# A change to a kernel

A Trainium2 kernel in raw Bass. Each change is traced through the code before it is run; then its result is given, and at the end why.

## The inputs

From the reference program:

~~~python
D_MODEL = 1024
BATCH = 1
SEQ = 128
DEPTH = 4
DEC_BATCH = 1
DEC_SEQ = 256
PAST_LEN = 128
GRID_W = 64
N_MIXERS = 4
N_LAYERS_POOL = (DEPTH + 3) // 4
N_LAYERS_SSD = (DEPTH + 2) // 4
N_LAYERS_CONV = (DEPTH + 1) // 4
N_LAYERS_ATTN = DEPTH // 4
N_MOD = 6
EPS = 1e-6
POOL_WINDOWS = (2, 4, 8, 16)
POOL_GROUP = D_MODEL // len(POOL_WINDOWS)
SSD_D_INNER = 2 * D_MODEL
SSD_HEAD_DIM = 64
SSD_HEADS = SSD_D_INNER // SSD_HEAD_DIM
SSD_GROUPS = 8
SSD_STATE = 128
SSD_CONV = 3
SSD_CHUNK = 128
SSD_GN = SSD_GROUPS * SSD_STATE
SSD_CONV_DIM = SSD_D_INNER + 2 * SSD_GN
SSD_IN_DIM = SSD_D_INNER + SSD_CONV_DIM + 2 * SSD_HEADS
CONF_KERNEL = 31
ATTN_HEADS = 8
ATTN_KV_HEADS = 2
ATTN_HEAD_DIM = 128
ROPE_THETA = 10000.0
Q_BLOCK = 128
FFN_DIM = 2816
FFN_CONV = 3
kernel_name = 'hybrid_diffusion_prefix_trunk_step'
~~~

The reference program's inputs, by name, type and shape:

~~~text
x_prompt: float32 [1, 128, 1024]
x_sample: float32 [1, 256, 1024]
state_ssd: float32 [1, 1, 2, 32, 64, 128]
cache_k: float32 [1, 1, 128, 2, 128]
cache_v: float32 [1, 1, 128, 2, 128]
c: float32 [1, 1024]
c_ctx: float32 [1024]
w_mod: float32 [4, 1024, 6144]
b_mod: float32 [4, 6144]
norm_g: float32 [4, 4, 1024]
pool_w: float32 [1, 4, 256, 256]
pool_scale: float32 [1, 1024]
ssd_w_in: float32 [1, 1024, 6208]
ssd_conv_w: float32 [1, 3, 4096]
ssd_conv_b: float32 [1, 4096]
ssd_dt_bias: float32 [1, 2, 32]
ssd_a_log: float32 [1, 2, 32]
ssd_d: float32 [1, 2, 32]
ssd_norm_g: float32 [1, 2048]
ssd_w_out: float32 [1, 2048, 1024]
conf_w_in: float32 [1, 1024, 2048]
conf_b_in: float32 [1, 2048]
conf_dw: float32 [1, 31, 1024]
conf_dw_b: float32 [1, 1024]
conf_ln_g: float32 [1, 1024]
conf_ln_b: float32 [1, 1024]
conf_w_out: float32 [1, 1024, 1024]
conf_b_out: float32 [1, 1024]
attn_w_qkv: float32 [1, 1024, 1536]
attn_q_g: float32 [1, 128]
attn_k_g: float32 [1, 128]
attn_w_o: float32 [1, 1024, 1024]
ffn_w_in: float32 [4, 1024, 5632]
ffn_dw: float32 [4, 3, 5632]
ffn_dw_b: float32 [4, 5632]
ffn_w_out: float32 [4, 2816, 1024]
~~~

## The kernel

This version passes the check below. Parts that the changes do not touch are left out, as marked.

~~~python
from contextlib import ExitStack
import numpy as np
import concourse.bass as bass
from concourse import mybir
F32 = mybir.dt.float32
F32R = mybir.dt.float32r
BF16 = mybir.dt.bfloat16
ALU = mybir.AluOpType
ACT = mybir.ActivationFunctionType
AX = mybir.AxisListType
P = 128
D = 1024
KD = D // P
CTX, LAT = 128, 256
LAT0 = CTX + 1
COLS = CTX + 1 + LAT + 1
AT = [0, LAT0, LAT0 + P]
# ... lines 18 to 25 left out
WINDOWS = (2, 4, 8, 16)
REACHED = P + max(WINDOWS) // 2
POOL_W = LAT0 + 2 * REACHED
POOL_LAT = [(LAT0, LAT0), (LAT0 + REACHED, COLS - REACHED)]
POOL_DEPTH = 4
# ... lines 31 to 39 left out
SCAN_SLOTS = SCAN_LAG + 1
C_SLOTS = 3
# ... lines 42 to 52 left out
QUARTER = 4
LANES = P // QUARTER
TAP_GROUPS = -(-TAPS31 // QUARTER)
# ... lines 56 to 62 left out
CONVOLVED_AT = [at - REACH for at in CGAP_AT]
LN_AT = [CONVOLVED_AT[0], CONVOLVED_AT[1], CONVOLVED_AT[1] + P]
LN_ORDER = [0, 1, *range(CONV_DVE, KD - 1), 2]
C_TAPS = CONV_DVE * TAPS31
C_BIN = C_TAPS + CONV_PE * QUARTER * TAP_GROUPS
C_DWB, C_LNG, C_LNB, C_ALL = (C_BIN + k * KD for k in (2, 3, 4, 5))
AH, AKV, AD = 8, 2, 128
REP = AH // AKV
PAST = 128
# ... lines 72 to 77 left out
SLOTS = 4
WIDE = 1024
# ... lines 80 to 82 left out
SHIFT0, SCALE0, GATE0, SHIFT1, SCALE1, GATE1 = range(6)
MOD_ORDER = [[SCALE0, SHIFT0, GATE0, SCALE1, SHIFT1, GATE1]] + [
    [SCALE0, SHIFT0, GATE0, SHIFT1, SCALE1, GATE1]] * (DEPTH - 1)
MOD_PIECES = 4
# ... lines 87 to 92 stand in the diff
MOD_SLOTS = 9
MOD_BYTES = 8 * D
MOD_BANK_COLS = 256
class Linear:
# ... lines 97 to 112 left out
        s.n0, s.conv0 = n, conv
# ... lines 114 to 121 left out
def mod_plan():
    total = 6 * DEPTH
    phases = [list(range(START_VECTORS))]
    while phases[-1][-1] + 1 < total:
        first = phases[-1][-1] + 1
        phases.append(list(range(first, min(first + END_VECTORS, total))))
    slot, uses, before, last, count = [], [], [], {}, {}
# ... lines 129 to 140 left out
def build_trunk(nc, a, out):
    lin, order, owner, dve_at = plan()
    phases, mod_slot, mod_uses, mod_before = mod_plan()
    chunks = len(owner)
    with ExitStack() as ctx:
        def sb(name, shape, dt=F32, stack=ctx):
            return stack.enter_context(nc.sbuf_tensor(name, shape, dt))
        def sem(name):
            return ctx.enter_context(nc.semaphore(name))
# ... lines 150 to 152 left out
        h_hi = sb("h_hi", [P, KD, COLS], F32R)
        with ExitStack() as part:
            under_h_lo = sb("under_h_lo", [P, KD, COLS], F32, part)
        h_lo = sb("h_lo", [P, KD, COLS], F32R)
# ... lines 157 to 166 left out
        w_hi = sb("w_hi", [P, SLOTS, WIDE], F32R)
        w_lo = sb("w_lo", [P, SLOTS, WIDE], F32R)
# ... lines 169 to 271 left out
        pool_sums = flat_wk[:, 0:len(WINDOWS) * COLS].rearrange("p (g n) -> p g n", g=len(WINDOWS))
        pooled_v = [flat_stage[:, k * 512:k * 512 + COLS] for k in range(POOL_DEPTH)]
# ... lines 274 to 282 left out
        state1 = [[under_h_lo[:, 2 * k + d, AT[1]:AT[1] + GW] for d in range(2)] for k in range(2)]
# ... lines 284 to 289 left out
        ln_inv = flat_stage[:, 512:515]
        pair = [ctx.enter_context(nc.psum_tensor(f"pair{i}", [P, 1024], F32)) for i in range(4)]
        def bank(i):
            return pair[i // 2][:, i % 2 * 512:(i % 2 + 1) * 512]
# ... lines 294 to 300 stand in the diff
            return h_rows[:, 0, :] if (t, c) == (0, 2) else wk[:, event(t, c) % 2, :]
# ... lines 302 to 308 stand in the diff
        cond_loaded = sem("cond_loaded")
        x_loaded = sem("x_loaded")
        vectors_loaded = sem("vectors_loaded")
        pool_loaded = sem("pool_loaded")
# ... lines 313 to 319 left out
        w_used = sem("w_used")
        mod_loaded = [sem(f"mod_loaded{i}") for i in range(MOD_SLOTS)]
        mod_used = sem("mod_used")
        mod_read = sem("mod_read")
        mod_done = sem("mod_done")
        coef_ready = sem("coef_ready")
# ... lines 326 to 331 left out
        sums_copied = sem("sums_copied")
        gate_spread = sem("gate_spread")
        gate_copied = sem("gate_copied")
        pooled_scaled = sem("pooled_scaled")
# ... lines 336 to 338 left out
        out_done = sem("out_done")
# ... lines 340 to 355 left out
        pooled_lo = sem("pooled_lo")
# ... lines 357 to 455 left out
        def stage_free(engine, e):
            if e >= 2:
                t, c = divmod(e - 2, 3)
                engine.wait_ge(h_lo_pool, lows_on_pool(t))
# ... lines 460 to 466 stand in the diff
        def tile_there(engine, m):
            if m >= CONV_DVE:
                engine.wait_ge(pe_conv, m - CONV_DVE + 1)
# ... lines 470 to 479 left out
        def wait_out(engine, t, c):
            if c < 2:
                engine.wait_ge(out_done, 2 * t + c + 1)
            else:
                engine.wait_ge(w_used, lin[OUT[t]].n0 + lin[OUT[t]].chunks)
# ... lines 485 to 500 left out
                    yield h, c, 3 * h + c
        def first_piece(n):
            return MOD_PIECES * phases[n][0]
# ... lines 504 to 511 stand in the diff
            if s < 2:
                return mod_raw[:, s, :]
            if n <= 1:
                return mod_more[:, s - 2, :]
            if n == 3:
                tile, at = mod_y[s - 2]
                return tile[:, at, :]
# ... lines 519 to 533 left out
        def _(sp):
            done = [0]
            def load_mod(p):
                if mod_before[p] is not None:
                    sp.wait_ge(mod_used, mod_before[p] + 1)
                i, j = divmod(p, MOD_PIECES)
                l = i // 6
                sp.dma_start(mod_tile(p), a["w_mod"][l, MOD_ORDER[l][i % 6], j]).then_inc(mod_loaded[mod_slot[p]], 16)
            def load_to(n):
                while done[0] < n:
                    m = done[0]
                    s = owner[m]
                    if m >= SLOTS:
                        sp.wait_ge(w_low_pool, m - SLOTS + 1)
                        sp.wait_ge(w_low_dve, dve_at[m - SLOTS])
                    sp.dma_start(raw[:, m % SLOTS, 0:s.width], a[s.name][m - s.n0]).then_inc(w_loaded[m % SLOTS], 16)
                    done[0] += 1
# ... lines 551 to 569 left out
            load_to(2)
            for p in range(2 * MOD_PIECES, 3 * MOD_PIECES):
                load_mod(p)
            sp.dma_start(rowc[:, :], a["pool_scale"].broadcast_to([P, D])).then_inc(pool_scale_loaded, 16)
            for p in range(3 * MOD_PIECES, MOD_PIECES * START_VECTORS):
                load_mod(p)
            load_to(4)
            load_ends(0, *range(MOD_PIECES))
            for to, name in ((taps, "taps"), (ssd_taps, "ssd_taps"), (dt_rows, "dt_rows"), (ssd_cols, "ssd_cols")):
                sp.dma_start(to[tuple(slice(None) for _ in to.shape)], a[name]).then_inc(tables_loaded, 16)
            load_to(lin["ffn_in0"].n0 + SLOTS)
            load_ends(0, MOD_PIECES, MOD_PIECES + 1)
            def scan_traffic():
                for g in range(GROUPS):
# ... lines 584 to 586 left out
                    else:
                        sp.wait_ge(h_lo_dve, lows_on_dve(1, 2))
                        sp.wait_ge(mod_used, end_pieces(1)[-1] + 1)
# ... lines 590 to 598 left out
            def g_read(i):
                return (MOD_BYTES * (i + 1) - 1) // (8 * COLS)
            for n, s in enumerate(order[1:], 1):
                if s.name.startswith("ffn_in"):
# ... lines 603 to 609 stand in the diff
                        load_ends(t, 0, 1)
                        load_to(s.n0 + 13)
                    load_gate(t)
                    load_to(s.n0 + s.chunks)
                    if t == 1:
                        load_ends(t, 0, 1)
                elif s.name.startswith("ffn_out"):
                    l = int(s.name[-1])
                    t = 2 * l + 1
                    for k in range(s.chunks):
                        load_to(s.n0 + k + 1)
                        if t < 7:
# ... lines 622 to 624 left out
                            for i in range(6):
                                if k == min(g_read(i) + 7, KF - 1):
                                    sp.wait_ge(w_used, s.n0 + g_read(i) + 1)
                                    load_ends(t, 2 + i)
                    if t < 7:
                        load_to(order[n + 1].n0 + SLOTS)
                        load_ends(t, *range(MOD_SLOTS, 12))
                elif s.name == "ssd_out":
                    load_to(s.n0 + SLOTS)
# ... lines 634 to 636 left out
                    load_to(s.n0 + 13)
                    sp.wait_ge(w_used, s.n0 + 6)
                    load_ends(2, 2, 7)
                    load_to(s.n0 + s.chunks)
                    sp.wait_ge(y_lo_ready, KI)
                    load_ends(2, 4, 5, 6)
                    sp.wait_ge(w_used, s.n0 + 11)
# ... lines 644 to 690 left out
        def _(pool):
            done = [0]
            def low_to(n):
                while done[0] < min(n, chunks):
                    m = done[0]
                    w = low_split(owner[m])
                    pool.wait_ge(w_rounded, m + 1)
                    pool.tensor_tensor(w_lo[:, m % SLOTS, 0:w], raw[:, m % SLOTS, 0:w],
                                       w_hi[:, m % SLOTS, 0:w].bitcast(F32), ALU.subtract).then_inc(w_low_pool, 1)
                    done[0] += 1
            def unit_low(t, c):
                e, cols = event(t, c), slice(AT[c], AT[c] + P)
# ... lines 703 to 757 left out
            def conf_pool():
                n0 = lin["conf_in"].n0
                wait_out(pool, 3, 2)
                pool.wait_ge(mod_used, end_pieces(3)[-1] + 1)
# ... lines 762 to 782 left out
            def rope_pool():
                n0 = lin["qk"].n0
                pool.wait_ge(attn_loaded, 32)
                for i, t in enumerate(QK_ORDER):
                    low_to(n0 + i + 5)
                    pool.wait_ge(qk_normed, i + 1)
                    to = q_turned[:, t, :] if t < AH else k_all[:, t - AH, PAST:]
# ... lines 790 to 812 left out
        def _(act):
            done = [0]
            def round_to(n):
                while done[0] < min(n, chunks):
                    m = done[0]
                    w = owner[m].width
                    act.wait_ge(w_loaded[m % SLOTS], 16 * (m // SLOTS + 1))
                    if m >= SLOTS:
                        act.wait_ge(w_used, m - SLOTS + 1)
                    act.activation(w_hi[:, m % SLOTS, 0:w], raw[:, m % SLOTS, 0:w], ACT.Copy).then_inc(w_rounded, 1)
                    done[0] += 1
# ... lines 824 to 827 left out
            def first(t, c):
                i = squares(t, c, 0)
                if t == 0:
                    act.wait_ge(pre_ready, c + 1)
                    act.activation(junk[:, :], sum_of(t, c), ACT.Square,
                                   accum_out=ssq[:, i:i + 1]).then_inc(ssq_ready, 1)
                elif t == 2:
                    act.wait_ge(ssd_inv_ready, 1)
                    wait_out(act, t, c)
                    act.activation(junk[:, :], pair[c][:, :], ACT.Square, scale=ssd_inv[:, c:c + 1],
                                   accum_out=ssq[:, i:i + 1]).then_inc(ssq_ready, 1)
                else:
                    wait_out(act, t, c)
                    act.activation(junk[:, :], pair[c][:, :], ACT.Square,
                                   accum_out=ssq[:, i:i + 1]).then_inc(ssq_ready, 1)
                root(i)
            def second(t, c):
                i = squares(t, c, 1)
                act.wait_ge(x_ready, event(t, c) + 1)
                act.activation(junk[:, :], x[:, c, :], ACT.Square, accum_out=ssq[:, i:i + 1]).then_inc(ssq_ready, 1)
                root(i)
            def unit_stage(t, c):
                e, s = event(t, c), STREAM[c]
                l, part = (t + 1) // 2, 2 * ((t + 1) % 2)
                turned_to = turned_pair(t, c)
                act.wait_ge(unit_turned, 2 * e + 1)
                act.wait_ge(coef_ready, 4 * l + part + 1)
                act.wait_ge(mod_done, vector_done(l, SHIFT1 if part else SHIFT0))
                stage_free(act, e)
                for k in range(4):
                    ins = act.activation(stage[:, e % 2, k, :], turned_to[:, k * P:(k + 1) * P], ACT.Identity,
                                         scale=coef[:, l % 2, part, s, k:k + 1],
                                         bias=modc[:, l % 2, SHIFT1 if part else SHIFT0, s, k:k + 1])
                ins.then_inc(stage_act, 1)
            def unit_high(t, c):
                e, cols = event(t, c), slice(AT[c], AT[c] + P)
                act.wait_ge(stage_act, e + 1)
                if c < 2:
                    act.wait_ge(stage_dve, e + 1)
                    act.activation(h_hi[:, :, cols], stage[:, e % 2, :, :], ACT.Copy).then_inc(h_hi_ready, 1)
                else:
                    for half in range(2):
                        ks = slice(4 * half, 4 * half + 4)
                        if half:
                            act.wait_ge(stage_dve, e + 1)
                        act.activation(h_hi[:, ks, cols], stage[:, e % 2, ks, :], ACT.Copy).then_inc(h_hi_ready, 1)
            def gate_copy(s):
                act.wait_ge(gate_spread, s + 1)
                act.activation(gb[:, s, :], pair[3][:, :], ACT.Copy).then_inc(gate_copied, 1)
# ... lines 877 to 889 stand in the diff
                unit_high(0, 1)
                unit_stage(0, 2)
                unit_high(0, 2)
                round_to(n + 4)
            def transition(t, n):
                first(t, 0)
                second(t, 0)
                first(t, 1)
                unit_stage(t, 0)
                second(t, 1)
                unit_high(t, 0)
                first(t, 2)
                unit_stage(t, 1)
                second(t, 2)
                unit_high(t, 1)
                round_to(n + 1)
                unit_stage(t, 2)
                unit_high(t, 2)
                round_to(n + 4)
# ... lines 909 to 916 left out
            def ffn_in(l):
                s = lin[f"ffn_in{l}"]
                p0 = l * PAIRS
                for j in range(FFN_TILES):
                    c, pr = s.conv0 + j, j // 2
                    if j % 2 == 0 and j:
                        act.wait_ge(gate_ready, p0 + pr)
                        act.activation(g_hi[:, pr - 1, :], gate[:, (pr - 1) % 2, :], ACT.Copy).then_inc(g_hi_ready, 1)
# ... lines 925 to 931 stand in the diff
                        act.wait_ge(conv_done, c)
                        act.activation(sil[:, pr % 2, :], acc[:, (j - 1) % 4, :], ACT.Silu).then_inc(sil_ready, 1)
                act.wait_ge(gate_ready, p0 + PAIRS)
                act.activation(g_hi[:, PAIRS - 1, :], gate[:, (PAIRS - 1) % 2, :], ACT.Copy).then_inc(g_hi_ready, 1)
            def ssd_conv():
                s = lin["ssd_conv"]
                for j in range(CONV_TILES):
                    act.wait_ge(w_used, s.n0 + j + 1)
# ... lines 940 to 943 left out
                    round_to(s.n0 + j + 5)
# ... lines 945 to 949 left out
            def z_evac(m):
                s = lin["ssd_z"]
                act.wait_ge(w_used, s.n0 + m + 1)
                act.activation(zt[:, m, :], z_bank(m)[:, 0:COLS], ACT.Silu).then_inc(evac, 1)
                round_to(s.n0 + m + 5)
            def dt_prepare():
                act.activation(rowc[:, 960:1024], dt_rows[:, 1, :], ACT.Exp).then_inc(dt_act, 1)
                act.wait_ge(w_used, lin["ssd_dt"].n0 + 1)
                act.activation(dt_columns, bank(7)[0:NDT, 0:COLS], ACT.Copy).then_inc(evac, 1)
                round_to(lin["ssd_dt"].n0 + 5)
# ... lines 960 to 974 left out
            def scan_act():
                for g, c, u, v in steps():
                    if c:
                        if v >= C_SLOTS:
                            act.wait_ge(s_y, latent_step(v - C_SLOTS) + 1)
                        for d in range(2):
                            act.wait_ge(s_cum, 2 * u + d + 1)
                            to, exponent = c_scaled[v % C_SLOTS], seg_bank(u, d)
                            if to is None:
                                to, exponent = c_split[:, 2 * d:2 * d + 2, :], exponent.rearrange("p (k n) -> p k n", k=2)
                            else:
                                to = to[:, d, :]
                            act.activation(to, exponent, ACT.Exp).then_inc(s_cexp, 1)
                    for d in range(2):
# ... lines 989 to 991 left out
                        to = decay[u % SCAN_SLOTS][:, d, :]
# ... lines 993 to 1011 left out
            def conf_mix():
# ... lines 1013 to 1026 left out
                for m in range(2 * KD):
# ... lines 1028 to 1030 left out
                    act.wait_ge(w_used, s.n0 + m + 1)
# ... lines 1032 to 1072 left out
            def qk_mix():
                s = lin["qk"]
                for i in range(QK + 1):
                    if i < QK:
                        t = QK_ORDER[i]
                        act.wait_ge(w_used, s.n0 + i + 1)
# ... lines 1079 to 1092 left out
                for c in range(3):
                    if c < 2:
                        act.wait_ge(v_done, c + 1)
                    else:
                        act.wait_ge(w_used, lin["v"].n0 + 2)
                    act.activation(v_rows[:, c, :], bank(c)[:, 0:AKV * AD], ACT.Copy).then_inc(v_copied, 1)
                round_to(lin["attn_out"].n0 + SLOTS)
            def attn_act():
                for u in range(3 * AH + 3):
# ... lines 1102 to 1117 left out
                    if u >= 3:
# ... lines 1119 to 1121 left out
                        act.activation(h_hi[:, h, AT[c]:AT[c] + P], bank(4 + b % 2)[:, 0:P], ACT.Copy).then_inc(att_hi, 1)
# ... lines 1123 to 1129 left out
                root(c)
            act.wait_ge(coef_ready, 1)
            for k in range(KD + 2):
                if k < KD:
# ... lines 1134 to 1141 stand in the diff
                    ins.then_inc(pooled_scaled, 1)
                if k >= 2:
                    act.wait_ge(pooled_shifted, k - 1)
                    act.activation(h_hi[:, k - 2, :], pooled_v[(k - 2) % POOL_DEPTH], ACT.Copy).then_inc(pooled_hi, 1)
            transition0(lin["ffn_in0"].n0)
            act.wait_ge(tables_loaded, 64)
            for l in range(DEPTH):
# ... lines 1149 to 1154 left out
                if l == 2:
                    conf_mix()
                    round_to(lin["conf_out"].n0 + KD)
                    transition(4, lin["ffn_in2"].n0)
                if l == 3:
                    qk_mix()
                    attn_act()
                    round_to(lin["attn_out"].n0 + KD)
# ... lines 1163 to 1166 left out
                round_to(lin[f"ffn_out{l}"].n0 + KF)
                if l + 1 < DEPTH:
                    transition(2 * l + 1, lin[["ssd_conv", "conf_in", "qk"][l]].n0)
                    if l == 1:
                        act.wait_ge(mod_used, end_pieces(3)[-1] + 1)
                        act.dma_start(conf_tab[:, :], a["conf_tab"]).then_inc(conf_loaded, 16)
                    if l == 2:
                        act.wait_ge(mod_used, end_pieces(5)[-1] + 1)
# ... lines 1175 to 1180 left out
        def _(vec):
# ... lines 1182 to 1184 left out
            def low_to(n):
                while done[0] < min(n, chunks):
                    m = done[0]
                    s = owner[m]
                    w0, w1 = low_split(s), s.width
                    if w0 < w1:
                        vec.wait_ge(w_rounded, m + 1)
                        vec.tensor_tensor(w_lo[:, m % SLOTS, w0:w1], raw[:, m % SLOTS, w0:w1],
                                          w_hi[:, m % SLOTS, w0:w1].bitcast(F32), ALU.subtract).then_inc(w_low_dve, 1)
                    done[0] += 1
            def mod_vector(i):
                l, v = i // 6, MOD_ORDER[i // 6][i % 6]
                vec.wait_ge(mod_used, MOD_PIECES * (i + 1))
                if i > START_VECTORS + END_VECTORS - 1 and (i - START_VECTORS) % END_VECTORS == 0 and i + 1 < 6 * DEPTH:
                    vec.wait_ge(mod_used, MOD_PIECES * (i + 2))
                vec.transpose(mod_turned[:, i % 2, :, :].rearrange("p t r -> p (t r)"),
                              mod_bank(i)).then_inc(mod_read, 1)
                vec.wait_ge(mod_read, i + 1)
                vec.tensor_tensor(modc[:, l % 2, v, :, :], mod_turned[:, i % 2, :, 0:2].rearrange("p t s -> p s t"),
                                  b_mod[:, l, v, :].unsqueeze(1).broadcast_to([P, 2, KD]), ALU.add).then_inc(mod_done, 1)
            def coefficient(l, part):
                v = [SCALE0, GATE0, SCALE1, GATE1][part]
                gain = gains[:, l, part, :].unsqueeze(1).broadcast_to([P, 2, KD])
                vec.wait_ge(mod_done, vector_done(l, v))
                if part % 2 == 0:
                    vec.scalar_tensor_tensor(out=coef[:, l % 2, part, :, :], in0=modc[:, l % 2, v, :, :], scalar=1.0,
                                             in1=gain, op0=ALU.add, op1=ALU.mult).then_inc(coef_ready, 1)
                else:
                    vec.tensor_tensor(coef[:, l % 2, part, :, :], modc[:, l % 2, v, :, :], gain, ALU.mult
                                      ).then_inc(coef_ready, 1)
# ... lines 1215 to 1229 left out
            def before_weigh(t, c):
                e = event(t, c)
                wait_out(vec, t, c)
                if e > 2 and last_unit(e - 2):
                    vec.wait_ge(unit_turned, 2 * (e - 2) + 2)
                vec.wait_ge(pool_scale_loaded, 16)
                vec.tensor_tensor(sum_of(t, c), pair[c][:, :], rowc[:, :], ALU.mult).then_inc(pre_ready, 1)
            def weigh(t, c):
                e, s = event(t, c), STREAM[c]
                to = sum_of(t, c)
                src = pair[c][:, :]
                if t == 0:
                    vec.wait_ge(pre_ready, c + 1)
                    src = to
                else:
                    wait_out(vec, t, c)
                    if e >= 2 and last_unit(e - 2):
                        vec.wait_ge(unit_turned, 2 * (e - 2) + 2)
                if t:
                    vec.wait_ge(gb_loaded, 16 * t)
                else:
                    vec.wait_ge(gate_copied, s + 1)
                vec.wait_ge(ssq_ready, squares(t, c, 0) + 1)
                vec.tensor_tensor(to, src, gb[:, s, :], ALU.mult).then_inc(weighed, 1)
            def residual(t, c):
                e, i = event(t, c), squares(t, c, 0)
                invert(i)
                if t == 2:
                    ch.did(vec.tensor_tensor(inv[:, i:i + 1], inv[:, i:i + 1], ssd_inv[:, c:c + 1], ALU.mult))
                    ch.wait()
                vec.wait_ge(weighed, e + 1)
                vec.scalar_tensor_tensor(out=x[:, c, :], in0=sum_of(t, c), scalar=inv[:, i:i + 1], in1=x[:, c, :],
                                         op0=ALU.mult, op1=ALU.add).then_inc(x_ready, 1)
            def unit(t, c):
                e, i = event(t, c), squares(t, c, 1)
                invert(i)
                vec.wait_ge(x_ready, e + 1)
                if e == 2:
                    vec.wait_ge(unit_turned, 2)
                vec.tensor_scalar(wk[:, e % 2, :], x[:, c, :], inv[:, i:i + 1], None, ALU.mult).then_inc(unit_ready, 1)
            def unit_stage(t, c):
                e, s = event(t, c), STREAM[c]
                l, part = (t + 1) // 2, 2 * ((t + 1) % 2)
                turned_to = turned_pair(t, c)
                vec.wait_ge(unit_turned, 2 * e + 2)
                vec.wait_ge(coef_ready, 4 * l + part + 1)
                vec.wait_ge(mod_done, vector_done(l, SHIFT1 if part else SHIFT0))
                stage_free(vec, e)
                for k in range(4, KD):
                    ins = vec.tensor_scalar(stage[:, e % 2, k, :], turned_to[:, k * P:(k + 1) * P],
                                            coef[:, l % 2, part, s, k:k + 1],
                                            modc[:, l % 2, SHIFT1 if part else SHIFT0, s, k:k + 1], ALU.mult, ALU.add)
                ins.then_inc(stage_dve, 1)
            def unit_low(t, c):
                e, cols = event(t, c), slice(AT[c], AT[c] + P)
                for half in range(2) if c == 2 else (1,):
                    ks = slice(0, KD) if c == 1 else slice(4 * half, 4 * half + 4)
                    vec.wait_ge(h_hi_ready, highs_made(t, c, half))
                    vec.tensor_tensor(h_lo[:, ks, cols], stage[:, e % 2, ks, :], h_hi[:, ks, cols].bitcast(F32),
                                      ALU.subtract).then_inc(h_lo_dve, 1)
            def transition0(n):
# ... lines 1291 to 1320 stand in the diff
                unit(t, 0)
                weigh(t, 1)
                residual(t, 1)
                unit_stage(t, 0)
                unit(t, 1)
                weigh(t, 2)
                residual(t, 2)
                unit_stage(t, 1)
                unit_low(t, 0)
                unit(t, 2)
                unit_low(t, 1)
                unit_stage(t, 2)
                low_to(n + 1)
                unit_low(t, 2)
                low_to(n + 4)
                end_vectors(t)
            def ffn_in(l):
                s = lin[f"ffn_in{l}"]
                p0 = l * PAIRS
                for j in range(FFN_TILES):
# ... lines 1341 to 1346 left out
                        vec.wait_ge(g_hi_ready, p0 + pr)
                        vec.tensor_tensor(g_lo[:, pr - 1, :], gate[:, (pr - 1) % 2, :], g_hi[:, pr - 1, :].bitcast(F32),
                                          ALU.subtract).then_inc(g_lo_ready, 1)
                    vec.wait_ge(tap_first, c + 1)
# ... lines 1351 to 1356 stand in the diff
                        mod_vector(phases[1][2])
                        coefficient(1, 0)
                    if j % 2:
# ... lines 1360 to 1366 left out
            def ssd_conv():
                s = lin["ssd_conv"]
                for j in range(CONV_TILES):
# ... lines 1370 to 1377 left out
                    low_to(s.n0 + j + 5)
                low_to(lin["ssd_z"].n0 + 4)
            def dt_prepare():
# ... lines 1381 to 1436 left out
                for h in range(HPG):
                    for to, rows in ((cum_ctx[:, h, :], cum_rows[:, 0, :]), (cum_lat[:, :, h, :], cum_rows[:, 1:3, :])):
                        vec.tensor_scalar(to, rows.bitcast(F32), head_col[:, h:h + 1], None, ALU.mult).then_inc(s_selected, 1)
# ... lines 1440 to 1512 left out
            def conf_mix():
# ... lines 1514 to 1519 left out
                for k in range(CONV_PE):
                    at = C_TAPS + k * QUARTER * TAP_GROUPS
# ... lines 1522 to 1564 left out
            def qk_mix():
                n0 = lin["qk"].n0
                vec.wait_ge(attn_loaded, 32)
                def rotate(i):
# ... lines 1569 to 1574 left out
                    to = q_turned[:, t, :] if t < AH else k_all[:, t - AH, PAST:]
                    vec.wait_ge(qk_cos, i + 1)
                    vec.wait_ge(qk_sin, i + 1)
                    vec.tensor_tensor(to, to, rot_sin[:, i % 2, :], ALU.add).then_inc(qk_turned, 1)
# ... lines 1579 to 1592 left out
            def attn_dve():
                def o_low(b):
                    h, c = b // 3, b % 3
                    vec.wait_ge(att_hi, b + 1)
                    cols = slice(AT[c], AT[c] + P)
# ... lines 1598 to 1625 left out
            vec.memset(h_hi[:, :, CTX:LAT0].bitcast(F32), 0.0)
            vec.memset(h_hi[:, :, COLS - 1:COLS].bitcast(F32), 0.0)
            vec.memset(h_lo[:, :, CTX:LAT0].bitcast(F32), 0.0)
            vec.memset(h_lo[:, :, COLS - 1:COLS].bitcast(F32), 0.0).then_inc(vec_init, 1)
# ... lines 1630 to 1635 left out
            mod_vector(0)
            coefficient(0, 0)
            vec.wait_ge(sums_made, 1)
            for g in range(len(WINDOWS)):
                vec.tensor_copy(pool_sums[:, g, :], bank((0, 1, 2, 4)[g])[:, 0:COLS]).then_inc(sums_copied, 1)
            mod_vector(1)
# ... lines 1642 to 1649 stand in the diff
                    for s, cols in enumerate((slice(0, LAT0), slice(LAT0, COLS))):
                        ins = vec.scalar_tensor_tensor(out=v[:, cols], in0=pool_sums[:, k // 2, cols],
                                                       scalar=modc[:, 0, SHIFT0, s, k:k + 1], in1=v[:, cols],
                                                       op0=ALU.mult, op1=ALU.add)
# ... lines 1654 to 1657 left out
                if k >= 2:
                    vec.wait_ge(pooled_hi, k - 1)
                    vec.tensor_tensor(h_lo[:, k - 2, :], pooled_v[(k - 2) % POOL_DEPTH], h_hi[:, k - 2, :].bitcast(F32),
                                      ALU.subtract).then_inc(pooled_lo, 1)
            transition0(lin["ffn_in0"].n0)
            vec.wait_ge(tables_loaded, 64)
            for l in range(DEPTH):
# ... lines 1665 to 1670 left out
                if l == 2:
                    conf_mix()
                    low_to(lin["conf_out"].n0 + KD)
                    transition(4, lin["ffn_in2"].n0)
                if l == 3:
                    qk_mix()
                    attn_dve()
                    low_to(lin["attn_out"].n0 + KD)
                    transition(6, lin["ffn_in3"].n0)
                ffn_in(l)
                low_to(lin[f"ffn_out{l}"].n0 + KF)
                if l + 1 < DEPTH:
                    transition(2 * l + 1, lin[["ssd_conv", "conf_in", "qk"][l]].n0)
                else:
                    for c in range(3):
                        weigh(7, c)
                        residual(7, c)
        @block.tensor
        def _(ten):
            def chunk_ready(n):
                ten.wait_ge(w_low_pool, n + 1)
                ten.wait_ge(w_low_dve, dve_at[n])
# ... lines 1693 to 1700 stand in the diff
                to = mod_bank(i)
                for k in range(2):
                    for q in range(4):
                        ins = ten.matmul(to[32 * q:32 * q + 32, :], cond32[:, 2 * j + k, :], w[:, k, :, q, :],
                                         start=j == 0 and k == 0, stop=j == MOD_PIECES - 1 and k == 1,
                                         skip_group_check=True)
                ins.then_inc(mod_used, 1)
# ... lines 1708 to 1711 left out
            def turn_gate(t):
                l, part = t // 2, 1 + 2 * (t % 2)
                ten.wait_ge(coef_ready, 4 * l + part + 1)
# ... lines 1715 to 1725 left out
            def tile(to, n, w, cols, behind=None):
                for k in range(KD):
                    if behind is not None and k == 4:
                        ten.wait_ge(h_lo_dve, lows_on_dve(behind, 2, 1))
                    wh, wl = (v[:, n % SLOTS, k * w:(k + 1) * w] for v in (w_hi, w_lo))
                    ten.matmul(to, wh, h_hi[:, k, cols], start=k == 0, stop=False, skip_group_check=True)
                    ten.matmul(to, wh, h_lo[:, k, cols], start=False, stop=False, skip_group_check=True)
                    ins = ten.matmul(to, wl, h_hi[:, k, cols], start=False, stop=k == KD - 1, skip_group_check=True)
                return ins
            def fill(t, first, last):
                ten.wait_ge(weighed, event(t, 0) + 1)
                for p in end_pieces(t)[first:last]:
                    mod_piece(p)
# ... lines 1739 to 1741 left out
            def in_tile(s, j, t):
                if t == 0 and j == 2:
                    ten.wait_ge(mod_read, START_VECTORS)
                elif t and j in (2, 3):
# ... lines 1746 to 1754 stand in the diff
                for half in range(2):
                    to = bank(2 * c + half)
                    wh, wl = (v[:, n % SLOTS, half * 512:(half + 1) * 512] for v in (w_hi, w_lo))
                    ten.matmul(to, hi[:, k, cols], wh, start=first, stop=False)
                    ten.matmul(to, lo[:, k, cols], wh, start=False, stop=False)
                    ins = ten.matmul(to, hi[:, k, cols], wl, start=False, stop=last)
                return ins
            def out_product(s, t, hi, lo, ready, free, started=False):
                count = s.chunks
                for k in range(count - TAIL):
                    chunk_ready(s.n0 + k)
# ... lines 1766 to 1770 left out
                    ins.then_inc(w_used, 1)
                for c in range(3):
                    for k in range(count - TAIL, count):
                        if c == 0:
                            chunk_ready(s.n0 + k)
                            ready(k)
                        ins = out_part(hi, lo, k, s.n0 + k, c, False, k == count - 1)
                        if c == 2:
                            ins.then_inc(w_used, 1)
                            if k == count - TAIL and t < 7:
                                turn_unit(t, 0)
                    if c < 2:
                        ins.then_inc(out_done, 1)
                if t < 7:
                    fills = FILLS[len(end_pieces(t))]
                    fill(t, 0, fills[0])
# ... lines 1787 to 1799 left out
            def ffn_out(l):
                s = lin[f"ffn_in{l}"]
                def free(c):
                    if l == 0 and c == 2:
                        ten.wait_ge(mod_read, START_VECTORS + END_VECTORS)
# ... lines 1805 to 1809 left out
            def z_tiles(first, last):
                z = lin["ssd_z"]
                for m in range(first, last):
# ... lines 1813 to 1817 left out
                    tile(z_bank(m)[:, 0:COLS], z.n0 + m, P, slice(0, COLS)).then_inc(w_used, 1)
            def dt_prepare():
                dt = lin["ssd_dt"]
                chunk_ready(dt.n0)
                tile(bank(7)[0:NDT, 0:COLS], dt.n0, NDT, slice(0, COLS)).then_inc(w_used, 1)
# ... lines 1823 to 1834 left out
                ten.matmul(bank(5)[:, 192:384], ones[:, :], adt.rearrange("p c h -> p (c h)"),
                           start=True, stop=True, skip_group_check=True).then_inc(dt_pe, 1)
# ... lines 1837 to 1845 left out
            def scan_pe():
# ... lines 1847 to 1872 left out
                def outside_of(u, d):
                    ten.matmul(seg_bank(u, d), ident_r[:, :], outside[:, d, :].unsqueeze(1).broadcast_to([P, HPG, P]),
                               start=False, stop=True, skip_group_check=True).then_inc(s_seg, 1)
# ... lines 1876 to 1886 left out
                for g, c, u, v in steps():
# ... lines 1888 to 1892 left out
                    cols = slice(c0, c0 + P)
# ... lines 1894 to 1900 left out
                    for d in range(2):
# ... lines 1902 to 1905 left out
                        ten.matmul(seg_bank(u, d), group_row[:, col:col + 1].broadcast_to([P, P]),
                                   (cum_lat[:, c - 1, :, :] if c else cum_ctx[:, :, :]).rearrange("p h i -> p (h i)"),
                                   start=True, stop=False,
                                   skip_group_check=True).then_inc(s_cum, 1)
# ... lines 1910 to 1996 left out
            def attn():
# ... lines 1998 to 2025 left out
                for c in range(3):
                    cols = slice(AT[c], AT[c] + P)
                    for k in range(KD):
                        n = v.n0 + k // 4
                        wh, wl = (z[:, n % SLOTS, k % 4 * AKV * AD:(k % 4 + 1) * AKV * AD] for z in (w_hi, w_lo))
# ... lines 2031 to 2033 left out
                        if c == 2 and k % 4 == 3:
                            ins.then_inc(w_used, 1)
# ... lines 2036 to 2094 left out
                out_product(lin["attn_out"], 6, h_hi, h_lo, ready, free)
            def pool_mix():
                for p in range(MOD_PIECES):
                    mod_piece(p)
                ten.wait_ge(pool_loaded, 16)
                def over_rows(to, rows, g):
                    ten.matmul(to[:, 0:LAT0], rows(0), pool_m[:, g, 0:LAT0], start=True, stop=True, skip_group_check=True)
                    for c in (1, 2):
                        at, col = POOL_LAT[c - 1]
                        ins = ten.matmul(to[:, col:col + REACHED], rows(c), pool_m[:, g, at:at + REACHED],
                                         start=c == 1, stop=c == 2, skip_group_check=True)
                    return ins
                def spread_gate(s):
                    for k in range(KD):
                        ins = ten.matmul(pair[3][:, k * P:(k + 1) * P], coef[:, 0, 1, s, k:k + 1].broadcast_to([P, P]),
                                         ident[:, :], start=True, stop=True, skip_group_check=True)
                    ins.then_inc(gate_spread, 1)
                for g in range(len(WINDOWS)):
                    ins = over_rows(bank((0, 1, 2, 4)[g]), lambda c: ones[:, :], g)
# ... lines 2114 to 2170 stand in the diff
            for l in range(DEPTH):
                if l == 1:
                    ssd()
                if l == 2:
# ... lines 2175 to 2188 left out
def pool_matrices():
    m = np.zeros((P, len(WINDOWS), POOL_W), np.float32)
    for g, win in enumerate(WINDOWS):
        for n in (CTX, LAT):
# ... lines 2193 to 2199 left out
            else:
                for i, (at, col) in enumerate(POOL_LAT):
                    m[:, g, at:at + REACHED] = f[i * P:(i + 1) * P, col - LAT0:col - LAT0 + REACHED]
# ... lines 2203 to 2276 left out
~~~

## The check

Each version is built for the chip and then run in the instruction-level simulator with its race detector on. The run must end, and the outputs must be finite and agree with the reference within bounds. A version can fail by a data race, a semaphore race, a deadlock, NaN or inf, wrong values, a read of memory that it has not written, or a refusal by the build. The simulator fills memory that was never written with NaN and refuses most reads of bytes that still belong to an earlier tile.

## Change 1, to the kernel above

~~~diff
--- before.py
+++ after.py
@@ -87,6 +87,8 @@
 START_VECTORS = 5
 START_SLOTS = 9
 SHIFT0_BEHIND = 3
+GATE1_BEFORE = 2
+GATE1_TURNED_BEHIND = 5
 END_VECTORS = 3
 INSIDE_SLOTS = 2
 INSIDE_FIRST = 2
@@ -294,7 +296,7 @@
         ROW_BANK = bank(4)
         def mod_bank(i):
             if i < START_VECTORS + END_VECTORS:
-                return bank((5, 3, 5, 0, 1, 7, 5, 6)[i])[:, 0:MOD_BANK_COLS]
+                return bank((5, 5, 5, 0, 1, 7, 5, 6)[i])[:, 0:MOD_BANK_COLS]
             r = (i - START_VECTORS) % END_VECTORS
             return bank(r // 2)[:, r % 2 * MOD_BANK_COLS:(r % 2 + 1) * MOD_BANK_COLS]
         def sum_of(t, c):
@@ -302,7 +304,7 @@
         def turned_pair(t, c):
             return pair[(3, 1, 2)[c] if t == 0 else 3]
         def pooled_bank(k):
-            return bank((6, 7, 0, 1)[k % POOL_DEPTH])
+            return bank((6, 7, 1, 3)[k % POOL_DEPTH])
         def tile_bank(j):
             return bank((j + 2) % 4)
         consts = sem("consts")
@@ -460,7 +462,7 @@
                 engine.wait_ge(h_lo_dve, lows_on_dve(t, c))
         def squares(t, c, which):
             if t == 0:
-                return 3 + ((0, 2), (1, 3), (4, 5))[c][which]
+                return 3 + ((0, 2), (1, 4), (3, 5))[c][which]
             return 3 + (2 * event(t, c) + which if t < 2 * DEPTH - 1 else 2 * event(t, 0) + c)
         def tap_bank(m):
             return bank((7, 6)[m % 2])[:, 0:CONVOLVED]
@@ -504,8 +506,10 @@
         def end_pieces(t):
             return range(first_piece(t + 1), first_piece(t + 1) + MOD_PIECES * len(phases[t + 1])) if t < 7 else range(0)
         def inside_piece(l, j):
-            i = j - INSIDE_FIRST + MOD_PIECES
-            return end_pieces(0)[i] if l == 0 and MOD_PIECES <= i < len(end_pieces(0)) else None
+            i = j - INSIDE_FIRST + GATE1_BEFORE
+            return end_pieces(0)[i] if l == 0 and GATE1_BEFORE <= i < len(end_pieces(0)) else None
+        def gate_turned_behind(t):
+            return 3 if t else GATE1_TURNED_BEHIND
         def mod_tile(p):
             n = max(m for m in range(len(phases)) if first_piece(m) <= p)
             s = mod_slot[p]
@@ -603,7 +607,7 @@
                     t = 2 * int(s.name[-1]) + 1
                     if t == 1:
                         for i in range(INSIDE_SLOTS, len(end_pieces(0)) - MOD_PIECES):
-                            load_to(s.n0 + INSIDE_FIRST + i + 2)
+                            load_to(s.n0 + INSIDE_FIRST + MOD_PIECES - GATE1_BEFORE + i + 2)
                             load_ends(0, MOD_PIECES + i)
                     else:
                         load_to(s.n0 + 7)
@@ -877,13 +881,13 @@
             def transition0(n):
                 gate_copy(0)
                 first(0, 0)
+                first(0, 1)
                 gate_copy(1)
-                first(0, 1)
                 second(0, 0)
+                first(0, 2)
                 second(0, 1)
-                first(0, 2)
+                second(0, 2)
                 round_to(n + 2)
-                second(0, 2)
                 unit_stage(0, 0)
                 unit_high(0, 0)
                 unit_stage(0, 1)
@@ -925,7 +929,7 @@
                     act.wait_ge(w_used, s.n0 + j + 1)
                     act.activation(acc[:, j % 4, :], tile_bank(j)[:, 0:COLS], ACT.Identity, scale=taps[:, l, j, 1:2],
                                    bias=taps[:, l, j, 3:4]).then_inc(acc_ready, 1)
-                    if j == 3:
+                    if j == gate_turned_behind(l):
                         copy_row(2 * l)
                     round_to(s.n0 + j + 5)
                     if j % 2:
@@ -1134,8 +1138,8 @@
                     act.wait_ge(pooled, k + 1)
                     if k >= POOL_DEPTH:
                         act.wait_ge(pooled_lo, k - POOL_DEPTH + 1)
-                    if k == POOL_DEPTH:
-                        round_to(2)
+                    if k in (POOL_DEPTH, POOL_DEPTH + 2):
+                        round_to(k // 2 - 1)
                     for s, cols in enumerate((slice(0, LAT0), slice(LAT0, COLS))):
                         ins = act.activation(pooled_v[k % POOL_DEPTH][:, cols], pooled_bank(k)[:, cols], ACT.Identity,
                                              scale=coef[:, 0, 0, s, k:k + 1])
@@ -1291,30 +1295,28 @@
                 mod_vector(2)
                 coefficient(0, 1)
                 before_weigh(0, 0)
+                before_weigh(0, 1)
                 weigh(0, 0)
-                before_weigh(0, 1)
                 residual(0, 0)
+                before_weigh(0, 2)
                 weigh(0, 1)
                 residual(0, 1)
                 unit(0, 0)
-                before_weigh(0, 2)
+                weigh(0, 2)
+                residual(0, 2)
                 unit(0, 1)
                 mod_vector(3)
                 coefficient(0, 2)
-                weigh(0, 2)
-                residual(0, 2)
+                unit(0, 2)
                 mod_vector(4)
-                unit(0, 2)
                 unit_stage(0, 0)
                 unit_stage(0, 1)
                 unit_low(0, 0)
+                unit_stage(0, 2)
                 unit_low(0, 1)
-                unit_stage(0, 2)
                 low_to(n + 1)
                 unit_low(0, 2)
                 low_to(n + 4)
-                mod_vector(phases[1][0])
-                coefficient(0, 3)
             def transition(t, n):
                 weigh(t, 0)
                 residual(t, 0)
@@ -1351,6 +1353,9 @@
                     vec.scalar_tensor_tensor(out=acc[:, j % 4, 0:COLS - 1], in0=b[:, 1:COLS], scalar=taps[:, l, j, 2:3],
                                              in1=acc[:, j % 4, 0:COLS - 1], op0=ALU.mult, op1=ALU.add).then_inc(conv_done, 1)
                     low_to(s.n0 + j + 5)
+                    if l == 0 and j == 3:
+                        mod_vector(phases[1][0])
+                        coefficient(0, 3)
                     if l == 0 and j == 7:
                         mod_vector(phases[1][1])
                     if l == 0 and j == 11:
@@ -1642,8 +1647,8 @@
             vec.wait_ge(mod_done, 2)
             vec.wait_ge(sums_copied, len(WINDOWS))
             for k in range(KD + 2):
-                if k == KD:
-                    low_to(2)
+                if k in (POOL_DEPTH + 1, POOL_DEPTH + 3):
+                    low_to(k // 2 - 1)
                 if k < KD:
                     vec.wait_ge(pooled_scaled, k + 1)
                     v = pooled_v[k % POOL_DEPTH]
@@ -1693,8 +1698,8 @@
             def mod_piece(p):
                 i, j = divmod(p, MOD_PIECES)
                 ten.wait_ge(mod_loaded[mod_slot[p]], 16 * mod_uses[p])
-                if j == 0 and i == 2:
-                    ten.wait_ge(mod_read, 1)
+                if j == 0 and i in (1, 2):
+                    ten.wait_ge(mod_read, i)
                 if j == 0 and i in (3, 4):
                     ten.wait_ge(pre_ready, 1)
                 w = mod_tile(p).rearrange("p (k t q c) -> p k t q c", k=2, q=4, c=32)
@@ -1746,9 +1751,9 @@
                     ten.wait_ge(mod_read, phases[t + 1][min(j - 1, len(phases[t + 1]) - 1)] + 1)
                 chunk_ready(s.n0 + j)
                 tile(tile_bank(j)[:, 0:COLS], s.n0 + j, P, slice(0, COLS), t if j == 0 else None).then_inc(w_used, 1)
-                if j == 3:
+                if j == gate_turned_behind(t):
                     turn_gate(t + 1)
-                if j == 4:
+                if j == gate_turned_behind(t) + 1:
                     ten.wait_ge(row_copied, t + 1)
             def out_part(hi, lo, k, n, c, first, last):
                 cols = slice(AT[c], AT[c] + P)
@@ -2114,57 +2119,61 @@
                 ins.then_inc(sums_made, 1)
                 ten.wait_ge(rows_ready, 3)
                 for k in range(KD):
-                    if k in (2, 3):
-                        ten.wait_ge(sums_copied, k - 1)
+                    if k == 2:
+                        ten.wait_ge(sums_copied, 2)
                     if k >= POOL_DEPTH:
                         ten.wait_ge(pooled_scaled, k - POOL_DEPTH + 1)
                     over_rows(pooled_bank(k), lambda c: h_rows[:, c, k * P:(k + 1) * P], k // 2).then_inc(pooled, 1)
                     if k == SHIFT0_BEHIND:
                         for p in range(MOD_PIECES, 2 * MOD_PIECES):
                             mod_piece(p)
-                for p in range(2 * MOD_PIECES, 3 * MOD_PIECES):
-                    mod_piece(p)
-                chunk_ready(0)
-                chunk_ready(1)
-                ten.wait_ge(pooled_lo, KD)
-                for c in range(3):
-                    cols = slice(AT[c], AT[c] + P)
-                    if c == 1:
-                        ten.wait_ge(mod_read, 2)
-                    if c == 2:
-                        ten.wait_ge(mod_read, 3)
-                        ten.wait_ge(sums_copied, len(WINDOWS))
-                    for g in range(4):
-                        to = pair[c][:, g * 256:(g + 1) * 256]
-                        for kk in range(2):
-                            k, at = 2 * g + kk, (2 * (g % 2) + kk) * 256
-                            wh, wl = (v[:, g // 2, at:at + 256] for v in (w_hi, w_lo))
-                            ten.matmul(to, h_hi[:, k, cols], wh, start=kk == 0, stop=False, skip_group_check=True)
-                            ten.matmul(to, h_lo[:, k, cols], wh, start=False, stop=False, skip_group_check=True)
-                            ins = ten.matmul(to, h_hi[:, k, cols], wl, start=False, stop=kk == 1, skip_group_check=True)
-                        if c == 2 and g % 2:
-                            ins.then_inc(w_used, 1)
-                    if c < 2:
-                        ins.then_inc(out_done, 1)
-                        if c == 0:
-                            ten.wait_ge(coef_ready, 2)
-                            ten.wait_ge(pooled_scaled, KD)
-                        else:
-                            ten.wait_ge(gate_copied, 1)
-                        spread_gate(c)
-                for p in range(3 * MOD_PIECES, 4 * MOD_PIECES - 1):
+                def product(g, c):
+                    chunk_ready(g // 2)
+                    ten.wait_ge(pooled_lo, 2 * g + 2)
+                    cols, to = slice(AT[c], AT[c] + P), pair[c][:, g * 256:(g + 1) * 256]
+                    for kk in range(2):
+                        k, at = 2 * g + kk, (2 * (g % 2) + kk) * 256
+                        wh, wl = (v[:, g // 2, at:at + 256] for v in (w_hi, w_lo))
+                        ten.matmul(to, h_hi[:, k, cols], wh, start=kk == 0, stop=False, skip_group_check=True)
+                        ten.matmul(to, h_lo[:, k, cols], wh, start=False, stop=False, skip_group_check=True)
+                        ins = ten.matmul(to, h_hi[:, k, cols], wl, start=False, stop=kk == 1, skip_group_check=True)
+                    return ins
+                v2 = 2 * MOD_PIECES
+                ten.wait_ge(sums_copied, len(WINDOWS))
+                for g in range(2):
+                    mod_piece(v2 + g)
+                    for c in range(3):
+                        ins = product(g, c)
+                ins.then_inc(w_used, 1)
+                mod_piece(v2 + 2)
+                ten.wait_ge(pooled_scaled, KD)
+                for c in range(2):
+                    product(2, c)
+                mod_piece(v2 + 3)
+                for c in range(2):
+                    product(3, c).then_inc(out_done, 1)
+                ten.wait_ge(coef_ready, 2)
+                spread_gate(0)
+                ten.wait_ge(mod_read, 3)
+                product(2, 2)
+                product(3, 2).then_inc(w_used, 1)
+                ten.wait_ge(gate_copied, 1)
+                spread_gate(1)
+                for p in range(3 * MOD_PIECES, 4 * MOD_PIECES):
                     mod_piece(p)
                 ten.wait_ge(gate_copied, 2)
                 turn_unit(0, 0)
-                for p in range(4 * MOD_PIECES - 1, START_VECTORS * MOD_PIECES):
-                    mod_piece(p)
                 ten.wait_ge(pre_ready, 2)
                 turn_unit(0, 1)
+                for p in range(4 * MOD_PIECES, 4 * MOD_PIECES + 2):
+                    mod_piece(p)
                 ten.wait_ge(pre_ready, 3)
                 turn_unit(0, 2)
+                for p in range(4 * MOD_PIECES + 2, START_VECTORS * MOD_PIECES):
+                    mod_piece(p)
                 ten.wait_ge(stage_act, 1)
                 ten.wait_ge(stage_dve, 1)
-                fill(0, 0, MOD_PIECES)
+                fill(0, 0, GATE1_BEFORE)
             ten.wait_ge(cond_ready, 1)
             ten.wait_ge(consts, CONSTS)
             pool_mix()
~~~

### Trace

1. The hunks, in order:
 - Constants: `GATE1_BEFORE = 2`, `GATE1_TURNED_BEHIND = 5`.
 - `mod_bank(1)`: bank 3 becomes bank 5.
 - `pooled_bank`: (6,7,0,1) becomes (6,7,1,3).
 - `squares` at t == 0: new indices.
 - `inside_piece`: starts at end piece 2. `gate_turned_behind` is new.
 - SP: `load_to` inside ffn_in0 runs two chunks further.
 - ScalarE `transition0`: `first`, `second` and `gate_copy` reordered. `copy_row` at j = 5 for l = 0.
 - Rounding of chunks 0 and 1 at k = 4 and 6; VectorE lows at k = 5 and 7.
 - VectorE `transition0` reordered; vector 5 and coefficient(0,3) go to ffn_in j = 3.
 - `mod_piece` wait for i in (1,2); `turn_gate` later; `pool_mix` products split.

2. Bank 5 for vectors 0, 1 and 2. Can vector 1 overwrite unread sums? Piece 4 waits `mod_read` ≥ 1, the transpose of vector 0, and piece 8 waits ≥ 2. VectorE issues `mod_vector(0)` early and `mod_vector(1)` before its pool loop. The latter needs `mod_used` 8, which the PE supplies behind k = 3 without waiting for a VectorE pool-loop step. No cycle, and the bank is handed over in order.

3. Pooled banks against the window sums (banks 0, 1, 2, 4). k = 0,1 use banks 6,7. k = 2 uses bank 1, the second sum, covered by `sums_copied` ≥ 2. k = 3 uses bank 3, which vector 1 has left. k = 4..7 wait `pooled_scaled` ≥ 1..4, one for each reused bank. The removed k = 3 wait guarded bank 1, which k = 2 now covers.

4. Products. `sums_copied` ≥ 4 comes first.
 - g = 0,1 write banks 0, 2, 4 for c = 0,1,2, while ScalarE may still read 6, 7, 1, 3: disjoint.
 - g = 2,3 for c = 0,1 write banks 1 and 3, behind `pooled_scaled` ≥ 8.
 - g = 2,3 for c = 2 write bank 5, behind `mod_read` ≥ 3.
 - `spread_gate(0)` writes banks 6 and 7, also behind `pooled_scaled` 8 and `coef_ready` 2.
 A second `start=True` in a bank clears bits only, and the earlier 256-column group has finished. Vector 2 accumulates in bank 5 between products, none of which touches bank 5 before its last piece.

5. Operands of products. Group g reads k = 2g, 2g+1 and waits `pooled_lo` ≥ 2g+2; VectorE waited `pooled_hi` k-1 before each low, so both halves are written. Weights: `chunk_ready(g // 2)`. ScalarE rounds chunk 0 at k = 4 before scaling, and VectorE asks at k = 5; chunk 1 goes at k = 6 and k = 7. SP loads both before piece 8. No cycle.

6. Counts. `w_used`: product(1,2) gives 1, after chunk 0 has served all c; product(3,2) gives 2. `wait_out(0,2)` wants 0+2. `out_done` becomes 1 and 2 from product(3,0) and product(3,1). The Trainium skill's TensorE page states that matmuls complete in program order, so each increment covers the earlier products.

7. `squares`. The new ScalarE order is first0, first1, second0, first2, second1, second2, giving 0..5. The table (0,2),(1,4),(3,5) says exactly that. VectorE inverts residual0, residual1, unit0, residual2, unit1, unit2: 0,1,2,3,4,5. The counters stay monotonic.

8. Does the reordered start deadlock? VectorE: `mod_vector(2)` needs 12 pieces, all issued before `spread_gate(0)`. `before_weigh` 0 and 1 need `out_done` 1, 2, which precede that gate wait. ScalarE `first(0,1)` needs `pre_ready` 2, then `gate_copy(1)` needs the second spread, which waits for `gate_copied` 1. `before_weigh(0,2)` comes after residual(0,0) and needs `w_used` 2, which depends on `mod_read` 3 only. `first(0,2)` follows second(0,0), whose `x_ready` 1 is there. All met.

9. Pieces 12..15 go to bank 0 behind `pre_ready` 1. Turn 0 writes pair 3 behind `gate_copied` 2; turn 1 pair 1 behind `pre_ready` 2; turn 2 pair 2 behind `pre_ready` 3. unit(0,2) overwrites wk slot 0 after `unit_turned` ≥ 2. Turn 2 needs unit(0,2), and pieces 18,19 follow it; VectorE now issues unit(0,2) before `mod_vector(4)`, which needs 20. The opposite order would hang; this one does not. `sum_of(0,2)` is `h_rows`, whose pooling reads precede `w_used` 2.

10. Stages. VectorE does stage 0, 1, low 0, stage 2, low 1. Stage 2 reuses slot 0 and waits for the lows of unit 0, issued before; low 1 reads slot 1. ScalarE rounds to 4 before the stages; SP's chunks 2 and 3 follow piece 19, whose load depends only on early pieces.

11. ffn_in0. Fill uses pieces 20, 21 (bank 7, after both stage reads of pair 3). Inside pieces are i = j: 22 at j = 2, 23 at j = 3, 24 at j = 4, 31 at j = 11. VectorE at j = 3 waits `mod_used` 24, at j = 7 wants 28, at j = 11 wants 32: each provided by the same j on the PE, whose tile needs conv j-4 and its `chunk_ready`. coefficient(0,3) makes `coef_ready` 4; `turn_gate(1)` waits for it behind tile 5, ScalarE copies at j = 5 and tile 6 waits `row_copied` 1. Both engines test zero for the same layer (t = 0, l = 0).

12. SP: i = 2 gives `load_to(n0+8)` then end piece 6; i = 7 gives n0+13 then piece 11. Could ScalarE's `round_to(n0+5)` at j = 0 block the PE before piece 22? Chunks n0..n0+3 were rounded and lowered in the transition and tiles 0..3 have four separate banks, so the PE reaches j = 3 without it. For a middle piece, 8 loads after an inside slot is freed around j = 6, with chunks through n0+9 loaded: no cycle.

13. Pieces 22 and 23 now stay in their slots until j = 2, 3. If they sit in `mod_more`, would ffn_in writes land on them? The slot plan (lines 129 to 140) and the placement of `mod_more` are left out. Later loads into their slots are guarded by `mod_before`. Nothing printed shows a conflict.

14. Every printed bank handover and count closes. The riskiest new access is product(2,2) into bank 5, where vector 2 was summed; `ten.wait_ge(mod_read, 3)` closes it. The residual doubt is the longer life of pieces 22 and 23 in unseen storage. The forecast is a pass.

Verdict before the run: it passes the check (chance of passing: 77 in 100).

### Result

The version passed the check. It also gave the right result on a Trainium2 chip.

## Why change 1 passed

A near version deadlocked:

~~~text
DeadlockException: Deadlock detected!
simulate(): machine quiescent with 46 timeline(s) still parked — deadlock:
  core 0 I-10009: parked on SemWait { wait: SyncWait { sync_type: semaphore, id: 160, ant_name: Some("pooled_lo"), wait_mode: sem_ge_imm, wait_value: Some(8), wait_reg: None }, receive_overhead_ns: 29 }
  core 0 I-1510: parked on SemWait { wait: SyncWait { sync_type: semaphore, id: 154, ant_name: Some("h_hi_ready"), wait_mode: sem_ge_imm, wait_value: Some(1), wait_reg: None }, receive_overhead_ns: 35 }
[cut]
~~~

From that version to this one:

~~~diff
--- before.py
+++ after.py
@@ -1648,5 +1648,5 @@
             vec.wait_ge(sums_copied, len(WINDOWS))
             for k in range(KD + 2):
-                if k > POOL_DEPTH and k % 2:
+                if k in (POOL_DEPTH + 1, POOL_DEPTH + 3):
                     low_to(k // 2 - 1)
                 if k < KD:
~~~

The easiest place to break is VectorE's making of the weights' low parts (`low_to`) inside the pool loop. The loop runs k = 0 to 9, and `if k in (POOL_DEPTH + 1, POOL_DEPTH + 3)` fires at 5 and 7 only, giving `low_to(1)` and `low_to(2)`. ScalarE has matching calls inside its own loop, `round_to(1)` at k = 4 and `round_to(2)` at k = 6, so both waits can be met.

The near version's `k > POOL_DEPTH and k % 2` also fires at k = 9, giving `low_to(3)`. That stands before the low half of k - 2 = 7, so `pooled_lo` stays at 7. VectorE's share of chunk 2 is not printed, but without one the extra call would do nothing and could not deadlock; with one it needs `w_rounded` 3. ScalarE makes that only in `transition0`'s `round_to(n + 2)`, behind `gate_copy(0)`, which waits for `gate_spread`. The tensor engine issues `spread_gate(0)` after `product(3, c)`, which waits `pooled_lo` ≥ 8. The cycle closes.

The message shows the wait on `pooled_lo` with value 8. The other printed wait, `h_hi_ready` 1, is likely a follower, since `unit_high` comes later. The `w_rounded` wait is in the cut part or unprinted. The deciding rule comes from the code: an in-order engine must not wait, before its own increment, for something that depends on that increment.

The trace in hindsight. The forecast was right. Step 5 decided it: "VectorE asks at k = 5; chunk 1 goes at k = 6 and k = 7", which recounts correctly, though it never tried k = 9. Step 8 is false in "depends on `mod_read` 3 only": before `product(3, 2)` the tensor engine also passes `ten.wait_ge(coef_ready, 2)` and `pooled_lo` ≥ 8; both are met, since `coefficient(0, 1)` precedes the `before_weigh` calls. Step 11 is false in "tile 6 waits `row_copied` 1": the wait stands after tile 6 has been issued, so it is tile 7 that it holds back; this does not change the outcome. Steps 11 and 12 partly rested on left-out lines (the tile's convolution wait, the slot reuse), and step 13 openly did. The run found no conflict over pieces 22 and 23; the chip's correct result agrees.

To carry over. When a call such as `low_to` is moved into a software-pipelined loop, evaluate its condition on the drain trips too (here k = 8 and 9), and check that the producer makes that count before it depends on this engine's remaining increments.
